# A change to a kernel

A Trainium2 kernel in Tile. Each change is traced through the code before it is run; then its result is given, and at the end why.

## The inputs

From the reference program:

~~~python
D_MODEL = 1024
BATCH = 1
SEQ = 512
DEPTH = 1
CTX_LEN = 256
GRID_W = 64
ATTN_HEADS = 8
ATTN_KV_HEADS = 2
ATTN_GROUP = ATTN_HEADS // ATTN_KV_HEADS
HEAD_DIM = 128
ROPE_AXIS_DIM = HEAD_DIM // 2
ROPE_THETA = 10000.0
Q_BLOCK = 128
GDN_HEADS = 8
GDN_DK = 128
GDN_DV = 128
GDN_CHUNK = 64
SHORT_CONV = 3
D_FF = 2816
FFN_CONV = 3
NORM_EPS = 1e-6
ATTN_Q_W = ATTN_HEADS * HEAD_DIM
ATTN_KV_W = ATTN_KV_HEADS * HEAD_DIM
GDN_QK_W = GDN_HEADS * GDN_DK
GDN_V_W = GDN_HEADS * GDN_DV
GDN_CONV_W = 2 * GDN_QK_W + GDN_V_W
IN_SPLITS = (ATTN_KV_W, ATTN_KV_W, GDN_CONV_W, 2 * GDN_HEADS, 2 * GDN_HEADS, ATTN_Q_W, GDN_V_W, 2 * D_MODEL)
CTX_COLS = 2 * ATTN_KV_W + GDN_CONV_W + 4 * GDN_HEADS
IN_COLS = CTX_COLS + ATTN_Q_W + GDN_V_W + 2 * D_MODEL
kernel_name = 'hybrid_gqa_gdn_convffn_prefix_block'
_drawn_inputs = setup_inputs
def setup_inputs(seed: int = 0) -> dict:
    key = jax.random.key(seed)
    ks = jax.random.split(key, 22)
    f32 = jnp.float32
    def dense(k, shape, fan_in, s=1.0):
        return s * (fan_in ** -0.5) * jax.random.normal(k, shape, f32)
    dt = jnp.exp(jax.random.uniform(ks[10], (DEPTH, 2, GDN_HEADS), f32,
                                    minval=math.log(1e-3), maxval=math.log(1e-1)))
    return {
        'x': jax.random.normal(ks[0], (BATCH, SEQ, D_MODEL), f32),
        'c': jax.random.normal(ks[1], (BATCH, D_MODEL), f32),
        'ctx': jax.random.normal(ks[2], (BATCH, CTX_LEN, D_MODEL), f32),
        'c_ctx': jax.random.normal(ks[3], (D_MODEL,), f32),
        'w_mod': dense(ks[4], (DEPTH, D_MODEL, 6 * D_MODEL), D_MODEL, 0.5),
        'b_mod': 0.02 * jax.random.normal(ks[5], (DEPTH, 6 * D_MODEL), f32),
        'w_in': dense(ks[6], (DEPTH, D_MODEL, IN_COLS), D_MODEL),
        'q_norm_w': 1.0 + 0.05 * jax.random.normal(ks[7], (DEPTH, HEAD_DIM), f32),
        'k_norm_w': 1.0 + 0.05 * jax.random.normal(ks[8], (DEPTH, HEAD_DIM), f32),
        'conv_qkv_w': dense(ks[9], (DEPTH, SHORT_CONV, GDN_CONV_W), SHORT_CONV),
        'a_log': jnp.log(jax.random.uniform(ks[11], (DEPTH, 2, GDN_HEADS), f32, minval=1.0, maxval=16.0)),
        'dt_bias': dt + jnp.log(-jnp.expm1(-dt)),
        'gdn_norm_w': 1.0 + 0.05 * jax.random.normal(ks[12], (DEPTH, GDN_DV), f32),
        'w_pa': dense(ks[13], (DEPTH, ATTN_Q_W, D_MODEL), ATTN_Q_W),
        'w_pd': dense(ks[14], (DEPTH, GDN_V_W, D_MODEL), GDN_V_W),
        'w_out': dense(ks[15], (DEPTH, D_MODEL, D_MODEL), D_MODEL),
        'w_up': dense(ks[16], (DEPTH, D_MODEL, 2 * D_FF), D_MODEL),
        'ffn_conv_w': dense(ks[17], (DEPTH, FFN_CONV, 2 * D_FF), FFN_CONV),
        'ffn_conv_b': 0.02 * jax.random.normal(ks[18], (DEPTH, 2 * D_FF), f32),
        'w_down': dense(ks[19], (DEPTH, D_FF, D_MODEL), D_FF),
        'final_norm_w': 1.0 + 0.05 * jax.random.normal(ks[20], (D_MODEL,), f32),
    }
def setup_inputs(seed=0):
    import zlib
    import numpy as np
    out = dict(_drawn_inputs(seed))
    spreads = {}
    factors = {'ctx': 5.821,
     'c_ctx': 3.131,
     'b_mod': 2.933,
     'q_norm_w': 8.0,
     'k_norm_w': 8.0,
     'gdn_norm_w': 8.0,
     'ffn_conv_b': 8.0}
    for name, (base, spread) in spreads.items():
        noise = np.random.default_rng([zlib.crc32(name.encode()), seed]).standard_normal(out[name].shape)
        drawn = base * np.exp(spread * noise) if base else spread * noise
        out[name] = jnp.asarray(drawn.astype(out[name].dtype))
    for name, factor in factors.items():
        out[name] = (out[name] * factor).astype(out[name].dtype)
    return out
~~~

## The kernel

This version passes the check below. Parts that the changes do not touch are left out, as marked.

~~~python
from contextlib import ExitStack
import concourse.bass as bass
import concourse.tile as tile
from concourse import mybir
F32 = mybir.dt.float32
F32R = mybir.dt.float32r
AF = mybir.ActivationFunctionType
ALU = mybir.AluOpType
AX = mybir.AxisListType
PSUM = bass.MemoryType.PSUM
DRAM = bass.MemoryType.DRAM
P = 128
D = 1024
# ... lines 14 to 17 left out
DFF = 2816
NFF = DFF // P
EPS = 1e-6
HD = 128
NH = 8
NP = 4
BIG = 1e30
NG, NX = 4, 1
NRM = "dve"
SOLVE = 2500000
POPS = (1, 3, 5, 7)
CHUNK, WK, W0, W1, RI, RS, RO = 1, 24, 66, 0, 3.0, 2.8, 2.0
# ... lines 30 to 35 stand in the diff
ORD = 'd4 g0 x0 x1 x2 x3 m0 x4 x5 x6 x7 x8 a1 x9 x10 x11 y0 b1 p0 m1 y1 p1 g2 p2 m2 y2 p3 g3 q4 m3 y3 r4 p5 p6 p7'
RK = 1.0
HB = 2
WS = [1.0, 1.0, 1.0]
WY = [2.0, 2.4, 0.8, 0.8, 1.0, 2.4]
TG = 1
WHB = 3
PMB = 1
XV, YV = 4, 0
NS = 2
MPA, MPD = .25, .14
DA = '203242'
# ... lines 48 to 67 left out
C_ID, C_ONE, C_MS, C_MI, C_TRI = 0, 128, 256, 512, 768
# ... lines 69 to 71 left out
def hybrid_layer_body(tc, x, ctxt, xT, consts, cols, rows, w_mod1, w_mod2, w_av, w_aq, w_cm, w_pa, w_pd, w_out,
                      w_up, w_down, outT, dbg=None):
    nc = tc.nc
    V, A, G, SP = nc.vector, nc.scalar, nc.gpsimd, nc.sync
    pinned = [False]
    class Ordered:
        def matmul(self, *a, **k):
            i = nc.tensor.matmul(*a, **k)
            return tc.keep_in_program_order(i) if pinned[0] else i
        def transpose(self, *a, **k):
            i = nc.tensor.transpose(*a, **k)
            return tc.keep_in_program_order(i) if pinned[0] else i
    T = Ordered()
    class Pairs(list):
        def __getitem__(self, i):
            if not isinstance(i, tuple):
                return list.__getitem__(self, i)
            return list.__getitem__(self, i[1] // 2)[:, i[1] % 2, i[2]]
    es = ExitStack()
# ... lines 91 to 98 stand in the diff
        else:
            (eng or V).tensor_scalar(out=out, in0=a, scalar1=s1, scalar2=s2, op0=op0, op1=op1)
# ... lines 101 to 107 stand in the diff
    def mm3(ps, wh, wl, xh, xl, k, n):
        T.matmul(ps, wh, xh, start=(k == 0), stop=False)
        T.matmul(ps, wh, xl, start=False, stop=False)
        T.matmul(ps, wl, xh, start=False, stop=(k == n - 1))
    def mm(ps, a, b, start=True, stop=True):
        T.matmul(ps, a, b, start=start, stop=stop)
    with es:
        cp = es.enter_context(tc.tile_pool(name="cp", bufs=1))
        dp = es.enter_context(tc.tile_pool(name="dp", bufs=1, space=DRAM))
        ws = es.enter_context(tc.tile_pool(name="ws", bufs=2))
        ps_es = ExitStack()
# ... lines 119 to 128 left out
        cr = es.enter_context(tc.tile_pool(name="cr", bufs=1, side="right"))
        cst = cr.tile([P, C_TRI], F32, name="cst")
        with sooner():
            SP.dma_start(cst[:, 0:C_MS], consts[:, 0:C_MS])
        ident = cst[:, C_ID:C_ID + 128]
        ones = cst[:, C_ONE:C_ONE + 128]
        msk_s = (cst[:, C_MS:C_MS + 128], cst[:, C_MS + 128:C_MS + 256])
# ... lines 136 to 138 left out
        with sooner():
            SP.dma_start(col, cols)
        for o in (8, 32):
            ts(col[:, S_BMOD + o:S_BMOD + o + 8], col[:, S_BMOD + o:S_BMOD + o + 8], 1.0, ALU.add)
        mhalf = cp.tile([P, 32], F32, name="mhalf")
        V.memset(mhalf, -0.5)
        half6 = cpad[:, S_END:S_END + 6]
        G.memset(half6, 0.5)
        epss = {v: cpad[:, S_END + 6 + i:S_END + 7 + i] for i, v in enumerate((1.0, 4.0, 512.0))}
        for v, t in epss.items():
            G.memset(t, v * EPS)
        mod = cr.tile([P, 48], F32, name="mod")
        modc = cp.tile([P, 16], F32, name="modc")
        def rsqrt(out, a, s, eps):
            n = a.shape[1]
            ts(out, a, s, ALU.mult, eps, ALU.add)
            tt(out, out, mhalf[:, 0:n], ALU.pow, G)
# ... lines 156 to 166 left out
        flat = lambda t: t.rearrange("p a b -> p (a b)")
        def load_w(src, nk=KT, pool=None, bufs=OH, n=None):
# ... lines 169 to 172 left out
            with first() if pool is None else ExitStack():
                SP.dma_start(raw[:, 0:n], src)
                act(hi[:, 0:n], raw[:, 0:n])
                tt(lo[:, 0:n], raw[:, 0:n], hi[:, 0:n], ALU.subtract, G if pinned[0] and POOLW else V)
            return hi, lo
        def gemm(ps, w, xh, xl, k0=0, n=KT, tot=KT):
            hi, lo = w
            for k in range(n):
                ks = slice(k * P, k * P + P)
                mm3(ps, hi[:, ks], lo[:, ks], xh[:, k0 + k, :], xl[:, k0 + k, :], k0 + k, tot)
        tdr = [dp.tile([P, NL], F32, name=f"tdr{i}") for i in range(2 * KT)]
        gdr = [dp.tile([P, NL], F32, name=f"gdr{i}") for i in range(NH)]
        gamdr = dp.tile([96, P], F32, name="gamdr")
        kTd = [dp.tile([P, NA], F32, name=f"kTd{i}") for i in range(NH)]
# ... lines 187 to 192 stand in the diff
        gam = cr.tile([P, 96], F32, name="gam")
        ngam = cp.tile([P, 96], F32, name="ngam")
        eg = cp.tile([P, 96], F32, name="eg")
        kdec = cp.tile([P, 96], F32, name="kdec")
        hks = [(cp if i else cr).tile([P, 6], F32, name=f"hk{i}") for i in range(NH)]
        glast = cp.tile([P, 96], F32, name="glast")
        qsc = [cp.tile([P, 8], F32, name=f"qsc{i}") for i in range(4)]
        rkk = [cp.tile([P, 6], F32, name=f"rkk{i}") for i in range(NH)]
        rkq = [cp.tile([P, 4], F32, name=f"rkq{i}") for i in range(NH)]
        hx_es = ExitStack()
        hxp = hx_es.enter_context(tc.tile_pool(name="hxp", bufs=1, side="right"))
        hxH = hxp.tile([P, KT, NL], F32R, name="hxH")
# ... lines 205 to 215 left out
        def gemm_steps(ps, w, xh, xl, n=KT, k0=0, tot=KT):
            hi, lo = w
            ch = chunk[0] * NL // ps.shape[1]
            for k in range(n):
                ks = slice(k * P, k * P + P)
# ... lines 221 to 226 left out
        def conv_taps(t1, tile_idx, ps, o, m):
            cw = col[:, S_CW + 3 * tile_idx:S_CW + 3 * tile_idx + 3]
            with first():
                act(t1[:, o:o + m], ps[:, 0:m], AF.Copy, scale=cw[:, 1:2])
                stt(t1[:, o + 1:o + m], ps[:, 0:m - 1], cw[:, 0:1], t1[:, o + 1:o + m], ALU.mult, ALU.add)
                stt(t1[:, o:o + m - 1], ps[:, 1:m], cw[:, 2:3], t1[:, o:o + m - 1], ALU.mult, ALU.add)
        def conv_silu(out, t1, n):
            with first():
                act(out[:, 0:n], t1[:, 0:n], AF.Tanh, scale=0.5)
                stt(out[:, 0:n], out[:, 0:n], 1.0, t1[:, 0:n], ALU.add, ALU.mult)
# ... lines 237 to 246 left out
        def tokens(h, part, src):
# ... lines 248 to 252 left out
            def piece(c0, m):
                pb = xbank()
                for i in range(m):
                    transpose(pb[:, i, :], src[:, (c0 + i) * P:(c0 + i + 1) * P])
                with first():
                    if part == 1:
                        act(o[:, c0 * P:(c0 + m) * P], flat(pb)[:, 0:m * P])
                    if part != 2:
                        for i in range(m):
                            act(pb[:, i, :], pb[:, i, :], AF.Square, accum_out=kss[:, c0 + i:c0 + i + 1])
                    if part == 2:
                        for i in range(c0, c0 + m):
                            act(o[:, i * P:(i + 1) * P], pb[:, i - c0, :], AF.Copy, scale=hks[h][:, i:i + 1])
            def finish():
                with first():
                    if part != 0:
                        SP.dma_start((None, ktd, vtd)[part][h], o)
                    if part != 2:
                        rr, q = (rkq, rkk)[part][h], (128.0, 1.0)[part]
                        act(rr, kss[:, 0:n], AF.Identity, scale=q, bias=epss[4 * q])
                        tt(rr, rr, mhalf[:, 0:n], ALU.pow, G)
                    if part == 1:
                        act(hks[h], kss[:, 0:n], AF.Identity, scale=0.25, bias=epss[1.0])
                        tt(hks[h], hks[h], half6, ALU.pow, G)
# ... lines 277 to 282 left out
        def defer(fn, age):
            late.append((tick[0] + age, fn))
        def flush(n=99):
            while late and n:
# ... lines 287 to 292 left out
        def head_out(h, part, o):
            if part != 2:
                SP.dma_start((qTd, kTd)[part][h], o[:, 0:(NL if part == 0 else NA)])
            defer(lambda: tokens(h, part, o), (AQ, age[0], age[0])[part])
        def z_proj(h):
            ps = mbank()
            yield from gemm_steps(ps, load_w(w_cm[24 + h]), hxH, hxL)
            with first():
                tz = stp.tile([P, 512], F32, name="tz", tag="t1", bufs=2)
                act(tz, ps, AF.Tanh, scale=0.5)
                o = cbuf()
                stt(o[:, 0:NL], tz, 1.0, ps, ALU.add, ALU.mult)
                SP.dma_start(szd[h], o[:, 0:NL])
        def gate_proj(c, pool=None):
            ps = mbank()
            yield from gemm_steps(ps, load_w(w_cm[32 + c]), hxH, hxL)
            with first():
                o = pool.tile([P, NL], F32, name="go", tag="gt", bufs=2) if pool else cbuf()
                act(o[:, 0:NL], ps, AF.Tanh, scale=0.5)
                SP.dma_start(tdr[c], o[:, 0:NL])
        def late_mods():
            cw = lmp[0].tile([P, D], F32, name="cw")
            ms = lmp[0].tile([P, 32], F32, name="ms")
            def row():
                return lmp[0].tile([P, D], F32, name="wl", tag="wl", bufs=2)
            SP.dma_start(cw, rows[R_C:R_END].partition_broadcast(P))
            th = row()
            act(th, cw, AF.Tanh, scale=0.5)
            stt(cw, th, 1.0, cw, ALU.add, ALU.mult)
            yield
            for j in range(24):
                wl = row()
                SP.dma_start(wl, w_mod2[j])
                tc.keep_in_program_order(V.scalar_tensor_tensor(out=wl, in0=wl, scalar=0.5, in1=cw, op0=ALU.mult, op1=ALU.mult,
                                                                accum_out=ms[:, j:j + 1]))
                if j % 8 == 7:
                    tt(mod[:, 9 + j:17 + j], ms[:, j - 7:j + 1], col[:, S_BMOD + 9 + j:S_BMOD + 17 + j], ALU.add)
                yield
        def gate_mods(pool, fs):
            two_rows = lambda: fs.tile([P, 2, D], F32, name="wl2", tag="ot")
            cw = pool.tile([P, D], F32, name="cw2")
            ms = pool.tile([P, 8], F32, name="ms2")
            SP.dma_start(cw, rows[R_C:R_END].partition_broadcast(P))
            th = two_rows()
            act(th[:, 0], cw, AF.Tanh, scale=0.5)
            stt(cw, th[:, 0], 1.0, cw, ALU.add, ALU.mult)
            yield
            for j in range(0, 8, 2):
                wl = two_rows()
                SP.dma_start(wl, w_mod2[24 + j:26 + j].rearrange("j p d -> p j d"))
                yield
                for i in range(2):
                    tc.keep_in_program_order(V.scalar_tensor_tensor(out=wl[:, i], in0=wl[:, i], scalar=0.5, in1=cw, op0=ALU.mult,
                                                                    op1=ALU.mult, accum_out=ms[:, j + i:j + i + 1]))
                yield
            tt(mod[:, 40:48], ms, col[:, S_BMOD + 40:S_BMOD + 48], ALU.add)
        lm_es, lmp, mods, mcount = ExitStack(), [], late_mods(), [0.0]
        def more_mods(rate):
            mcount[0] += rate
            while mcount[0] >= 1:
                mcount[0] -= 1
                next(mods, None)
# ... lines 355 to 363 left out
        with m1_es:
# ... lines 365 to 368 left out
            def ordered_load(out, in_):
                i = SP.dma_start(out, in_)
                if LPIN:
                    tc.keep_in_program_order(i)
            hw = []
            for op in LORD.split():
                i = int(op[1])
                with sooner():
# ... lines 377 to 383 left out
                    else:
                        xs.append(m1.tile([P, 2, D], F32, name="xs", tag="in", bufs=WB))
# ... lines 386 to 391 left out
            with sooner():
                ordered_load(tabs.rearrange("p a b -> p (a b)"), consts[:, C_COS:C_END])
                ordered_load(wrow, rows[0:512].partition_broadcast(P))
            SP.dma_start(cst[:, C_MS:C_TRI], consts[:, C_MS:C_TRI])
            cs = m1.tile([P, 16], F32, name="cs")
            act(cs, col[:, S_C:S_C + 16], AF.Tanh, scale=0.5)
            stt(cs, cs, 1.0, col[:, S_C:S_C + 16], ALU.add, ALU.mult)
# ... lines 399 to 403 left out
            for i in range(3):
                for t in range(2):
                    act(hxH[:, 6:8, :].rearrange("p a b -> p (a b)"), xs[i][:, t, :], AF.Square, accum_out=ss[:, 2 * i + t:2 * i + t + 1])
                sl = slice(2 * i, 2 * i + 2)
                rsqrt(rs[:, sl], ss[:, sl], 1.0 / D, EPS)
# ... lines 409 to 411 left out
            wsl = lambda k: slice(k * P, k * P + P)
            def gemv(nb, k0=0, k1=KT):
# ... lines 414 to 416 left out
                for k in range(k0, k1):
                    wm, j = wms[2 * nb + k // 4], k % 2
                    if k >= int(FKS[nb]):
                        mm(ps[0:2], cs[:, 2 * k:2 * k + 2], wm[:, k % 4, :], False, k == KT - 1)
                        continue
                    if j == 0:
# ... lines 423 to 425 left out
                        tt(wml, wm[:, k % 4:k % 4 + 2, :], wmh, ALU.subtract, G if k % 4 == 0 and str(nb) in GN else V)
# ... lines 427 to 431 left out
            def mod_cols(nb, mrow):
# ... lines 433 to 435 left out
                ks = slice(2 * nb, 2 * nb + 2)
                p4 = pst.rearrange("p (s k) r -> p s k r", s=2)
                for j, md in enumerate((mod, modc)):
                    tt(m2(md, 0)[:, :, ks], p4[:, :, :, j], m2(col, S_BMOD)[:, :, ks], ALU.add)
                    tt(m2(md, 0)[:, :, ks], p4[:, :, :, 2 + j], m2(md, 0)[:, :, ks], ALU.add)
# ... lines 441 to 443 left out
            def x_cols(j):
# ... lines 445 to 452 left out
                else:
                    V.tensor_copy(dst, pt)
            def modulate(kp):
                for (hh, hl, md, pair), st in zip(sides, stash):
                    n = hh.shape[2]
                    hfs = []
                    for a in range(2):
                        k = 2 * kp + a
                        hf = m1.tile([P, n], F32, name="hf", tag="hf%d" % n, bufs=HB)
                        if n == NL or YV:
                            ts(hf, st[kp][:, a, :], md[:, 8 + k:9 + k], ALU.mult, md[:, k:k + 1], ALU.add,
                               G if YV == 2 and n < NL else V)
                        else:
                            act(hf, st[kp][:, a, :], AF.Identity, scale=md[:, 8 + k:9 + k], bias=md[:, k:k + 1])
# ... lines 467 to 471 left out
            def early_proj(k, heads=slice(0, NS)):
# ... lines 473 to 481 left out
            V.memset(wz.bitcast(F32), 0.0)
# ... lines 483 to 486 left out
            def step(what, i):
# ... lines 488 to 505 left out
                elif what in "qr":
                    early_proj(i, slice(0, 1) if what == "q" else slice(1, NS))
# ... lines 508 to 522 left out
        def decays(g1):
            rowt = g1.tile([P, 32], F32, name="rowt")
            SP.dma_start(rowt, rows[R_A:R_C].partition_broadcast(P))
            trt = g1.tile([P, 2, P], F32, name="trt")
            SP.dma_start(flat(trt), consts[:, C_TRI:C_COS])
# ... lines 528 to 536 left out
            for d in range(2):
                act(v4(beta)[:, d], psc[:, :, d * 8:d * 8 + 8].rearrange("p c h -> p h c"), AF.Tanh, scale=0.5)
                tt(v4(da)[:, d], psc[:, :, 16 + d * 8:24 + d * 8].rearrange("p c h -> p h c"),
                   rowt[:, 16 + d * 8:24 + d * 8].unsqueeze(2).to_broadcast([P, 8, 6]), ALU.add)
            ts(beta, beta, 1.0, ALU.add, 0.5, ALU.mult)
            act(rowt[:, 0:16], rowt[:, 0:16], AF.Exp)
            act(e1, da, AF.Abs)
            act(e1, e1, AF.Exp, scale=-1.0)
            ts(s1, e1, 2.0, ALU.add)
            V.reciprocal(s1, s1)
            tt(s1, s1, e1, ALU.mult)
            tt(s2, s1, s1, ALU.mult)
            ts(pl, s2, 1.0 / 15, ALU.mult)
            for c in (13, 11, 9, 7, 5, 3):
                stt(pl, pl, 1.0 / c, s2, ALU.add, ALU.mult)
            stt(pl, pl, 1.0, s1, ALU.add, ALU.mult)
            ts(pl, pl, 2.0, ALU.mult)
            stt(da, da, 0.0, pl, ALU.max, ALU.add)
            for d in range(2):
                tt(v4(da)[:, d], v4(da)[:, d], rowt[:, d * 8:d * 8 + 8].unsqueeze(2).to_broadcast([P, 8, 6]), ALU.mult)
# ... lines 557 to 564 left out
            V.tensor_copy(gam, pg[:, 0:96])
            ts(ngam, gam, -1.0, ALU.mult)
            act(eg, gam, AF.Exp)
            tt(kdec, pg[:, 128:224], gam, ALU.subtract)
            act(kdec, kdec, AF.Exp)
            act(glast, pg[:, 128:224], AF.Exp)
            yield
            pgt = xbank()[0:96, 0, :]
            T.transpose(pgt, gam, ident)
            gsb = g1.tile([96, P], F32, name="gsb")
            V.tensor_copy(gsb, pgt)
            SP.dma_start(gamdr, gsb)
# ... lines 577 to 586 left out
        with kv_es:
# ... lines 588 to 593 left out
            for (o, ti, r) in ((kA, 0, R_KW), (kB, 1, R_KS), (qA, 0, R_QW), (qB, 1, R_QS)):
                tt(v3(o), v3(tabs[:, ti, :]), wrow[:, r:r + 128].unsqueeze(1).to_broadcast([P, 4, 128]), ALU.mult, G if TG else V)
            def rope(out, src, ta, tb, tmp):
                tt(v3(out), v3(src), ta.unsqueeze(1).to_broadcast([P, 2, 128]), ALU.mult)
                b4 = tb.rearrange("p (a two f) -> p a two f", two=2, f=32)
                for hf in range(2):
                    for h in range(2):
                        s5 = src[:, h * 128:h * 128 + 128].rearrange("p (a two f) -> p a two f", two=2, f=32)
                        o5 = tmp[:, h * 128:h * 128 + 128].rearrange("p (a two f) -> p a two f", two=2, f=32)
                        tt(o5[:, :, hf, :], s5[:, :, 1 - hf, :], b4[:, :, hf, :], ALU.mult)
                tt(out, out, tmp, ALU.add)
            def columns(blk, t, qt, pt=None):
# ... lines 606 to 609 left out
                ts_ = slice(t * P, t * P + P)
                hi, lo = (KH, KL) if blk == 0 else (QH[blk - 2], QL[blk - 2])
                split(hi[:, :, ts_], lo[:, :, ts_], pt)
            pend, dec = [], decays(kvp)
            pinned[0] = KPIN
            psc = next(dec)
            for blk in range(6):
# ... lines 617 to 621 left out
                for t in range(6 if blk < 2 else 4):
# ... lines 623 to 625 left out
                    sl = slice(tk * P, tk * P + P)
                    for k in range(KT):
                        hi, lo = w2[k // wk]
                        wsl = slice((k % wk) * wn, (k % wk) * wn + wn)
# ... lines 630 to 634 left out
                    if (blk, t) in DAT:
                        next(dec, None)
                    if blk == 1:
                        split(VH[:, t, :], VL[:, t, :], pq[:, 0:256])
                        V.tensor_copy(psc[:, t, :], pq[:, 256:288])
                        continue
# ... lines 641 to 666 left out
            for i in range(FQ):
                next(fillA, None)
            pinned[0] = False
        tb_es.close()
        with at_es:
            at2 = at_es.enter_context(tc.tile_pool(name="at2", bufs=1, reuse_waits="tile"))
            aps = at_es.enter_context(tc.tile_pool(name="aps", bufs=1, space=PSUM, reuse_waits="tile"))
            def scores(h, t):
                sl = slice(t * P, t * P + P)
                pS = aps.tile([P, 1024], F32, name="pS", tag="pS")
                for (c0, n) in ((0, 512), (512, 256)):
                    o, kh, kl = pS[:, c0:c0 + n], KH[:, h // 4, c0:c0 + n], KL[:, h // 4, c0:c0 + n]
# ... lines 679 to 685 left out
            def norm(pm, r):
                if NRM == "act":
                    act(pm, pm, AF.Copy, scale=r)
                else:
                    ts(pm, pm, r, ALU.mult, eng=G if NRM == "pool" else V)
            def probs(h, t, pm):
                if t == 0:
                    hold["ao"] = at2.tile([P, NL], F32, name="ao", tag="ao", bufs=2)
                if t % 2 == 0:
                    hold["PH"] = at2.tile([P, 6, 256], F32R, name="PH", tag="PH", bufs=2)
                    hold["PL"] = at2.tile([P, 6, 256], F32R, name="PL", tag="PL", bufs=2)
                ao, PH, PL = hold["ao"], hold["PH"], hold["PL"]
                sl = slice((t % 2) * P, (t % 2) * P + P)
# ... lines 699 to 703 left out
                def values():
                    po = abank()[:, 0:256]
                    vs = slice((h // 4) * 128, (h // 4) * 128 + 128)
# ... lines 707 to 711 left out
                    if t == 3:
                        SP.dma_start(atd[h], ao)
                return values if t % 2 == 1 else None
            def softmax(h, t, pS):
                mx = at2.tile([P, 4], F32, name="mx", tag="mx", bufs=4)
                pm = at2.tile([P, NA], F32, name="pm", tag="pm", bufs=3)
                sc = qsc[h // 2][:, 2 * t + h % 2:2 * t + h % 2 + 1]
                with sooner():
                    V.tensor_reduce(out=mx[:, 0:1], in_=pS[:, 0:NA], axis=AX.X, op=ALU.max)
                    stt(mx[:, 1:2], mx[:, 0:1], -1.0, sc, ALU.mult, ALU.mult)
                    act(pm, pS[:, 0:NA], AF.Exp, scale=sc, bias=mx[:, 1:2], accum_out=mx[:, 2:3])
                with first():
# ... lines 724 to 729 stand in the diff
                pS, pms, pv = scores(0, 0), {}, None
                yield F0
                for u in range(U + 2):
                    if u < U:
                        pms[u] = softmax(*at(u), pS)
                    if u + 1 < U:
                        pS = scores(*at(u + 1))
                    yield F1
                    if pend:
                        columns(*pend.pop(0), xbank()[:, 0:2, :])
# ... lines 740 to 745 stand in the diff
                    yield F3
                    pv = nxt
            pinned[0] = PIN
            for n in attend():
                for _ in range(n):
                    next(fillA, None)
            for _ in fillA:
                pass
            chunk[0] = CHUNK
            pinned[0] = False
        ge = ExitStack()
# ... lines 757 to 759 left out
        with early():
# ... lines 761 to 764 left out
            for t in (TTm, Tm):
                G.memset(t, 0.0)
# ... lines 767 to 771 left out
        def gdn_prep(p, eng=G):
            kT = gq.tile([P, 2, NA], F32, name="kT", align_bytes=2048, tag="kT", bufs=2)
            for hh in range(2):
                SP.dma_start(kT[:, hh, :], kTd[2 * p + hh])
            g = gq.tile([P, 32], F32, name="g", tag="g", bufs=2)
            gT = gq.tile([P, 32], F32, name="gT", tag="gT", bufs=2)
            V.memset(g[:, 24:32], 0.0)
            for d in range(2):
                for hh in range(2):
                    r0 = d * 48 + (2 * p + hh) * 6
                    u = slice(12 * d + 6 * hh, 12 * d + 6 * hh + 6)
                    stt(g[:, u], beta[:, r0:r0 + 6], -1.0, rkk[2 * p + hh], ALU.mult, ALU.mult)
                    tt(g[:, u], g[:, u], rkk[2 * p + hh], ALU.mult)
            V.transpose(gT, g)
# ... lines 786 to 791 stand in the diff
                    SP.dma_start(D.rearrange("p a b -> p (a b)"),
                                 gamdr[r0:r0 + 6, :].rearrange("a b -> (a b)").partition_broadcast(P))
                    tt(D, D, msk_s[d].unsqueeze(1).to_broadcast([P, 6, P]), ALU.add, eng)
                    for c in range(6):
                        act(D[:, c, :], D[:, c, :], AF.Exp, scale=-1.0, bias=gam[:, r0 + c:r0 + c + 1])
                tt(NN[:, u, :], NN[:, u, :], Gb, ALU.add, eng)
            return [kT, gT, NN]
        def gdn_solve(pre, eng):
            kT, gT, NN = pre
            for hh in range(2):
                for (c0, n) in ((0, 4), (4, 2)):
                    pb = gks.tile([P, 4, P], F32, name="pk", tag="pk")
                    for i in range(n):
                        sl = slice((c0 + i) * P, (c0 + i + 1) * P)
                        mm(pb[:, i, :], kT[:, hh, sl], kT[:, hh, sl])
                    u = slice(hh * 6 + c0, hh * 6 + c0 + n)
                    with sooner():
                        tt(NN[:, u, :], NN[:, u, :], pb[:, 0:n, :], ALU.mult)
                    yield
            with solver():
                q4 = lambda nm: gq.tile([P, 32, 32], F32, name=nm, align_bytes=2048, tag="q4", bufs=3)
                C = q4("C")
                for b in range(4):
                    sb = slice(32 * b, 32 * b + 32)
                    V.transpose(C[sb, :, 12:24].rearrange("p j u -> p u j"), NN[sb, :, sb])
                    act(C[sb, :, 0:12], NN[sb, :, sb].rearrange("p u j -> p j u"))
                G.memset(C[:, :, 24:32], 0.0)
                X = q4("X")
                V.transpose(flat(X), flat(C))
                tt(X, X, gT.unsqueeze(2).to_broadcast([P, 32, 32]), ALU.mult)
                R = q4("R")
                G.memset(R, 0.0)
                G.memset(flat(R)[:, 0:1024:33], 1.0)
                if True:
                    for j in range(31):
# ... lines 827 to 829 left out
                        tt(pv, X[:, j, j + 1:32].unsqueeze(2).to_broadcast([P, m, n]),
                           R[:, j:j + 1, 0:n].to_broadcast([P, m, n]), ALU.mult, eng)
                        tt(R[:, j + 1:32, 0:n], R[:, j + 1:32, 0:n], pv, ALU.add, eng)
            pre.append(R)
        def gdn_solved(pre, keep, part=None):
            put = tc.keep_in_program_order if keep else lambda i: i
            with solver():
                if part != 1:
                    kT, gT, NN, R = pre
                    put(V.tensor_tensor(out=R, in0=R, in1=gT.unsqueeze(2).to_broadcast([P, 32, 32]), op=ALU.mult))
                if part != 0:
                    R = pre.pop()
                    pre += [gq.tile([P, 32, 32], F32, name=nm, align_bytes=2048, tag="q4", bufs=3) for nm in ("o_tr", "o_nt")]
                    for o, r in zip(pre[3:], (R, R.rearrange("p i k -> p k i"))):
                        put(V.transpose(o.rearrange("p u s -> p s u"), r))
        def gdn_inv(p, pre):
            kT, gT, NN, o_tr, o_nt = pre
            w3 = lambda t, c: flat(t)[:, 0:384].rearrange("p (u c) -> p u c", c=c)
            q = lambda a: slice(32 * a, 32 * a + 32)
            AB = ((0, 0, 1), (1, 1, 0), (0, 2, 3), (1, 3, 2))
            TOP = ((0, 1), (3, 2))
            HV = ((slice(0, 64), slice(64, 128)), (slice(64, 128), slice(0, 64)))
            us = (slice(0, 12), slice(12, 24))
            TT, TN = (o_tr, o_nt), (o_nt, o_tr)
            pys = [w3(pbank(), 32) for _ in AB]
            for u in range(12):
                for (d, a, b), py in zip(AB, pys):
                    mm(py[q(a), u, :], NN[q(b), u, q(a)], TT[d][q(b), 12 * d + u, :])
            with sooner():
                for i, ((d, a, b), py) in enumerate(zip(AB, pys)):
                    (V.tensor_copy if i % 2 else act)(Y1[q(a)], py[q(a)])
                for d, b in ((0, 2), (0, 3), (1, 0), (1, 1), (0, 0), (0, 1), (1, 2), (1, 3)):
                    G.tensor_copy(TTm[q(b), d, :, q(b)], TT[d][q(b), us[d], :])
# ... lines 863 to 869 left out
            with sooner():
                for (d, e, f), pz in zip(AB, pzs):
                    (act if e % 2 else V.tensor_copy)(TTm[q(e), d, :, q(f)], pz[q(e)])
                for d in range(2):
                    a, b = TOP[d]
                    V.transpose(Tm[q(b), :, 32 * (a % 2):32 * (a % 2) + 32], TTm[q(a), d, :, q(b)])
            yield WY[1]
            for hh in range(2):
                pys = [w3(pbank(), 64) for _ in range(2)]
                for u in range(6):
                    for d in range(2):
                        sA, sB = HV[d]
                        mm(pys[d][sA, u, :], NN[sB, hh * 6 + u, sA], TTm[sB, d, hh * 6 + u, sB])
                with sooner():
                    for d in range(2):
                        sA, sB = HV[d]
                        (V.tensor_copy if d else act)(Y2[hh][sA], pys[d][sA])
# ... lines 887 to 898 left out
        def gdn_load(p):
# ... lines 900 to 902 left out
            for hh in range(2):
                h = 2 * p + hh
                SP.dma_start(flat(vtok[:, 6 * hh:6 * hh + 6, :]), vtd[h])
                SP.dma_start(flat(ktok[:, 6 * hh:6 * hh + 6, :]), ktd[h])
                SP.dma_start(qT[:, hh, :], qTd[h])
            return qT, ktok, vtok
        def gdn_scan(p, pre, seqs, nxt):
# ... lines 910 to 915 left out
            def decay_mask(c):
                M2 = gpool[0].tile([P, 2, 2, P], F32, name="M2", tag="M2", bufs=4)
                for d in range(2):
                    for hh in range(2):
                        SP.dma_start(M2[:, d, hh, :], gamdr[cidx(d, hh, c), :].partition_broadcast(P))
                    tt(M2[:, d], M2[:, d], msk_i[d].unsqueeze(1).to_broadcast([P, 2, P]), ALU.add, G)
                    for hh in range(2):
                        kc = cidx(d, hh, c)
                        act(M2[:, d, hh, :], M2[:, d, hh, :], AF.Exp, bias=ngam[:, kc:kc + 1])
                return M2
            def intra(c):
                M2 = masks[c]
# ... lines 928 to 930 left out
                for d in range(2):
                    tt(M2[:, d], pb[:, 0:2, :], M2[:, d], ALU.mult)
                return M2
            masks = {c: decay_mask(c) for c in (4, 3, 5, 2)}
            PTs = {}
            for st in range(6):
# ... lines 937 to 948 left out
                for d in range(2):
                    c = seq[d][st]
                    if S[d] is not None:
                        r = gpool[0].tile([P, 2, P], F32, name="r", tag="r", bufs=2)
                        for hh in range(2):
                            u = hh * 6 + c
                            kc = cidx(d, hh, c)
                            stt(r[:, hh, :], pks[d][:, hh, :], eg[:, kc:kc + 1], vtok[:, u, :], ALU.mult, ALU.subtract)
# ... lines 957 to 965 left out
                for d in range(2):
                    c = seq[d][st]
                    if st < 5:
                        dk = gpool[0].tile([P, 2, P], F32, name="dk", tag="dk", bufs=2)
                        for hh in range(2):
                            kc = cidx(d, hh, c)
                            act(dk[:, hh, :], pds[d][:, hh, :], AF.Copy,
                                scale=kdec[:, kc:kc + 1])
                    if lat:
                        dl = gpool[0].tile([P, 2, P], F32, name="dl", tag="dl", bufs=6)
                        V.tensor_copy(dl, pds[d][:, 0:2, :])
# ... lines 977 to 979 left out
                    if st < 5:
# ... lines 981 to 986 left out
                        else:
                            for hh in range(2):
                                kc = cidx(d, hh, c)
                                stt(Sn[:, hh, :], S[d][:, hh, :], glast[:, kc:kc + 1], pu[:, hh, :], ALU.mult, ALU.add)
                    if lat:
# ... lines 992 to 994 left out
                        for hh in range(2):
                            kc = cidx(d, hh, c)
                            if st < 4:
                                act(oacc[:, hh, c - 2, :], pq[:, hh, :], AF.Copy, scale=eg[:, kc:kc + 1])
                            else:
                                stt(oacc[:, hh, c - 2, :], pq[:, hh, :], eg[:, kc:kc + 1], oacc[:, hh, c - 2, :], ALU.mult, ALU.add)
# ... lines 1001 to 1006 left out
                if st >= 4:
                    for d in range(2):
# ... lines 1009 to 1014 left out
                        tt(oacc[:, :, c - 2, :], oacc[:, :, c - 2, :], pe[:, 0:2, :], ALU.add)
            hold[p] = oacc
        def gdn_out(p):
# ... lines 1018 to 1023 left out
            for hh in range(2):
                tt(f[:, 4 * hh:4 * hh + 4], rqh(p, hh), rqh(p, hh), ALU.mult)
            tt(f, f, oss, ALU.mult)
            rsqrt(f, f, 1.0 / HD, EPS)
            for hh in range(2):
                tt(f[:, 4 * hh:4 * hh + 4], f[:, 4 * hh:4 * hh + 4], rqh(p, hh), ALU.mult)
# ... lines 1030 to 1032 left out
            for hh in range(2):
                sz = gpool[0].tile([P, NL], F32, name="sz", tag="sz", bufs=2)
                SP.dma_start(sz, szd[2 * p + hh])
# ... lines 1036 to 1038 left out
                stt(sz, flat(pb), gwh, sz, ALU.mult, ALU.mult)
                if p < 2:
                    SP.dma_start(gdr[2 * p + hh], sz)
# ... lines 1042 to 1045 left out
        def gsplit(h):
            if h % 2 == 0:
                if h < 4:
                    ts_ = [gq.tile([P, 32, 32], F32R, name="g_s", align_bytes=2048, tag="q4", bufs=3) for _ in range(2 if h == 0 else 1)]
                    if h == 2:
                        ts_.append(gq.tile([P, 12, P], F32R, name="g_n", align_bytes=2048, tag="NN", bufs=2))
                elif h == 4:
                    ts_ = [gq.tile([P, 12, P], F32R, name="g_n", align_bytes=2048, tag="NN", bufs=2),
# ... lines 1054 to 1058 left out
                ts_ = [flat(t) for t in ts_]
# ... lines 1060 to 1063 left out
        def gdn_reload():
            yield from gdn_out(2)
            for h in range(4):
                sz = gpool[0].tile([P, NL], F32, name="sz", tag="sz", bufs=2)
                SP.dma_start(sz, gdr[h])
# ... lines 1069 to 1073 left out
        with early():
            pre = gdn_prep(0, V if P0 else G)
        pas_es, y_es, yt = ExitStack(), ExitStack(), []
        gpool, ready = [], []
        def filler():
# ... lines 1079 to 1088 left out
            while late:
# ... lines 1090 to 1094 left out
            def load_at(pool, h0):
# ... lines 1096 to 1100 left out
                for i in range(4):
                    gt = atA.tile([P, NL], F32, name="gt", tag="gt", bufs=2)
                    SP.dma_start(gt, atd[h0 + i])
# ... lines 1104 to 1110 left out
            next(mods)
            atB = pas_es.enter_context(tc.tile_pool(name="atB", bufs=1, side="right", reuse_waits="tile"))
            load_at(atB, 4)
            def finish_pa(c, pa):
                ga = atA.tile([P, 512], F32, name="ga", tag="gt", bufs=2)
                SP.dma_start(ga, tdr[c])
                stt(ga, ga, 1.0, pa, ALU.add, ALU.mult)
                SP.dma_start(tdr[c], ga)
# ... lines 1119 to 1126 left out
            def finish_pd(c, pd):
                yH, yL = yt
                gd = yp.tile([P, 512], F32, name="gd", tag="gd", bufs=2)
                SP.dma_start(gd, tdr[KT + c])
                ga = yp.tile([P, 512], F32, name="ga", tag="ga", bufs=2)
                SP.dma_start(ga, tdr[c])
                stt(gd, gd, 1.0, pd, ALU.add, ALU.mult)
                tt(gd, gd, ga, ALU.add, G)
                act(yH[:, c, :], gd, AF.Copy, scale=0.5)
# ... lines 1136 to 1141 left out
        def head_steps(ps, w, xs, h):
            ks = slice(h * P, h * P + P)
            mm3(ps, w[0][:, ks], w[1][:, ks], xs[h][0], xs[h][1], h, NH)
        def head_gemm(ps, w, xs, rate):
            for h in range(NH):
                while xs[h] is None:
# ... lines 1148 to 1151 left out
        def paired(w, c, xs, finish, rate):
            two = [(mbank(), load_w(w[c + i])) for i in range(2)]
            for h in range(NH):
                while xs[h] is None:
# ... lines 1156 to 1164 left out
        def weave(g, rate):
            for w in g:
                count[0] += rate * (w or 1)
                while count[0] >= 1.0:
                    count[0] -= 1.0
                    next(fill, None)
        def both(a, b):
            for w in a:
                next(b, None)
# ... lines 1174 to 1181 left out
        weave(gdn_solve(pre, G if 0 in SPOOL else V), RK)
        gdn_solved(pre, False)
        weave(wait(W0), 1.0)
        def stage(p, pre, nxt):
            inv = gdn_inv(p, pre)
            if nxt is not None:
                yield from both(inv, gdn_solve(nxt, G if p + 1 in SPOOL else V))
            else:
                yield from inv
        for p in range(NP):
# ... lines 1192 to 1195 left out
            while not gpool or len(ready) < 2 * p + 2:
                next(fill)
# ... lines 1198 to 1202 left out
        next(last)
# ... lines 1204 to 1212 left out
        for c in range(KT):
            SP.dma_start(x1[c], xT[:, c, :])
        with ExitStack() as fe:
            fs = fe.enter_context(tc.tile_pool(name="fs", bufs=1, reuse_waits="tile"))
            HT = NL // 2
            half = lambda i: slice(i * HT, i * HT + HT)
# ... lines 1219 to 1221 left out
            def add_sq(c, i):
                sq = fs.tile([P, HT], F32, name="sq", tag="sq", bufs=2)
                act(sq, x1[c][:, half(i)], AF.Square)
                if c == 0:
                    V.tensor_copy(acc[i], sq)
                elif c < KT - 1:
                    tt(acc[i], acc[i], sq, ALU.add)
# ... lines 1229 to 1376 left out
def _layout(i):
# ... lines 1378 to 1408 left out
    qw, kw = np.asarray(i["q_norm_w"])[0], np.asarray(i["k_norm_w"])[0]
# ... lines 1410 to 1444 left out
~~~

## The check

Each version is built for the chip and then run in the instruction-level simulator with its race detector on. The run must end, and the outputs must be finite and agree with the reference within bounds. A version can fail by a data race, a semaphore race, a deadlock, NaN or inf, wrong values, a read of memory that it has not written, or a refusal by the build. The simulator fills memory that was never written with NaN and refuses most reads of bytes that still belong to an earlier tile. Tile gives a tile its slot at its first write; tiles of one tag take their slots in the order in which the code first writes them, while other ready work may be reordered; a deadlock over slots is found when the kernel is built.

## Change 1, to the kernel above

~~~diff
--- before.py
+++ after.py
@@ -30,6 +30,7 @@
 RI0 = 2.4
 NB = 6 - NX
 POOLW = 0
+ND, DN = 4, 2
 KV = 10
 GN = ''
 FKS = '4466'
@@ -91,8 +92,15 @@
     def dump(name, ap):
         if dbg is not None and name in dbg:
             SP.dma_start(dbg[name], ap)
+    strict = [False]
+    def put(i):
+        return tc.keep_in_program_order(i) if strict[0] else i
+    def in_order(fn, *a):
+        strict[0] = True
+        fn(*a)
+        strict[0] = False
     def tt(out, a, b, op, eng=None):
-        (eng or V).tensor_tensor(out=out, in0=a, in1=b, op=op)
+        put((eng or V).tensor_tensor(out=out, in0=a, in1=b, op=op))
     def ts(out, a, s1, op0, s2=None, op1=None, eng=None):
         if op1 is None:
             (eng or V).tensor_scalar(out=out, in0=a, scalar1=s1, scalar2=None, op0=op0)
@@ -101,7 +109,7 @@
     def stt(out, a, s, b, op0, op1):
         V.scalar_tensor_tensor(out=out, in0=a, scalar=s, in1=b, op0=op0, op1=op1)
     def act(out, a, f=AF.Copy, **kw):
-        A.activation(out, a, f, **kw)
+        put(A.activation(out, a, f, **kw))
     def split(hi, lo, src):
         act(hi, src)
         tt(lo, src, hi, ALU.subtract)
@@ -187,6 +195,7 @@
         qTd = [dp.tile([P, NL], F32, name=f"qTd{i}") for i in range(NH)]
         ktd = [dp.tile([P, NA], F32, name=f"ktd{i}") for i in range(NH)]
         vtd = [dp.tile([P, NA], F32, name=f"vtd{i}") for i in range(NH)]
+        nnd = [dp.tile([P, 6 * P], F32, name=f"nnd{i}") for i in range(ND)]
         szd = [dp.tile([P, NL], F32, name=f"szd{i}") for i in range(NH)]
         atd = [dp.tile([P, NL], F32, name=f"atd{i}") for i in range(NH)]
         beta = cr.tile([P, 96], F32, name="beta")
@@ -724,6 +733,37 @@
                     V.reciprocal(mx[:, 3:4], mx[:, 2:3])
                     norm(pm, mx[:, 3:4])
                 return pm
+            def decays():
+                NN = at2.tile([P, 6, P], F32, name="NN0")
+                Gb = at2.tile([P, 6, P], F32, name="Gb0")
+                rows6 = lambda d, h: slice(d * 48 + h * 6, d * 48 + h * 6 + 6)
+                def masks(D, d, h):
+                    SP.dma_start(D.rearrange("p a b -> p (a b)"),
+                                 gamdr[rows6(d, h), :].rearrange("a b -> (a b)").partition_broadcast(P))
+                    tt(D, D, msk_s[d].unsqueeze(1).to_broadcast([P, 6, P]), ALU.add, G)
+                def decay(D, d, h, c0):
+                    for c in range(c0, c0 + DN):
+                        kc = rows6(d, h).start + c
+                        act(D[:, c, :], D[:, c, :], AF.Exp, scale=-1.0, bias=gam[:, kc:kc + 1])
+                def merge(h):
+                    tt(NN, NN, Gb, ALU.add, G)
+                    SP.dma_start(nnd[h], NN.rearrange("p a b -> p (a b)"))
+                for h in range(ND):
+                    yield 0, lambda: masks(NN, 0, h)
+                    yield 0, lambda: masks(Gb, 1, h)
+                    yield 1, lambda: None
+                    for D, d in ((NN, 0), (Gb, 1)):
+                        for c in range(0, 6, DN):
+                            yield 1, lambda: decay(D, d, h, c)
+                    yield 0, lambda: merge(h)
+            pieces, left = decays(), [0.0]
+            def decay_pieces():
+                left[0] += 1
+                while left[0] > 0:
+                    share, fn = next(pieces, (99, None))
+                    left[0] -= share
+                    if fn:
+                        in_order(fn)
             def attend():
                 U = 4 * NH
                 at = lambda u: (u // 4, u % 4)
@@ -740,6 +780,7 @@
                     nxt = None
                     if 0 < u <= U:
                         nxt = probs(*at(u - 1), pms.pop(u - 1))
+                        decay_pieces()
                     yield F2
                     if pv is not None:
                         pv()
@@ -786,6 +827,9 @@
             NN = gq.tile([P, 12, P], F32, name="NN", align_bytes=2048, tag="NN", bufs=2)
             for hh in range(2):
                 u = slice(6 * hh, 6 * hh + 6)
+                if 2 * p + hh < ND:
+                    SP.dma_start(flat(NN[:, u, :]), nnd[2 * p + hh])
+                    continue
                 Gb = gq.tile([P, 6, P], F32, name="Gb", tag="Gb", bufs=1)
                 for d, D in ((0, NN[:, u, :]), (1, Gb)):
                     r0 = d * 48 + p * 12 + hh * 6
~~~

### Trace

1. The diff, hunk by hunk.
 - `ND, DN = 4, 2`: new constants.
 - `strict`, `put`, `in_order`: a flag that passes `tt` and `act` instructions through `tc.keep_in_program_order`.
 - `act` gains the same `put`.
 - `nnd`: four DRAM tiles [128, 768] in `dp`.
 - Attention phase: `decays()`, `decay_pieces()`, SBUF tiles `NN0` and `Gb0` [128, 6, 128] F32 in `at2`. They read `gamdr`, `gam`, `msk_s`.
 - `attend`: one `decay_pieces()` call per `probs`.
 - `gdn_prep`: heads below 4 load `nnd[2p+hh]` and skip the mask and exp work.
 - No PSUM bank or explicit semaphore is touched.

2. Names. `def decays()` rebinds the earlier `def decays(g1)` in the same function, since `with` opens no scope. Does the old caller break? `pend, dec = [], decays(kvp)` runs inside `with kv_es:`, before the new def executes, and holds an already built generator. The later caller is `pieces, left = decays(), [0.0]`, with no argument. Each call meets its own definition. `gdn_solved` binds its own local `put`, and its lambda form still works. In the new generator, `D` is local through `for D, d in ...` and is not read earlier there. The global D = 1024 is unaffected.

3. Late binding. The lambdas close over `h`, `D`, `d`, `c`. Could they see a later value? `decay_pieces` does `share, fn = next(pieces, (99, None))` and then `in_order(fn)` before the next `next`, so the generator is still suspended at that yield. For h=0, D=NN, c=2 the call is `decay(NN, 0, 0, 2)`, covering columns 2 and 3. Nothing is stored for later.

4. Count of calls. A head costs 0+0+1 for the masks and the empty piece, then 2×3 decay pieces at 1 each, then a merge at 0: 7 units.
 - Call 1: left=1; masks d=0, masks d=1, empty piece; left=0.
 - Calls 2 to 4: NN columns 0-1, 2-3, 4-5. Calls 5 to 7: Gb likewise.
 - Call 8: merge(0), both masks of head 1, empty piece.
 - Call 15 does merge(1), call 22 merge(2). Call 28 is the last exp of head 3.
 - Call 29: merge(3) at share 0, left still 1, then (99, None) makes it −98.
 - Calls 30 to 32: left is −97, −96, −95, so the loop does not run.
 `U = 4 * NH` = 32 and the guard `0 < u <= U` gives 32 calls. The driver `for n in attend()` exhausts the generator. All four `nnd` tiles are therefore written in the trace before `gdn_prep(0)`.

5. Arithmetic. The old row base is `d * 48 + p * 12 + hh * 6`, and with h = 2p+hh that is d·48 + h·6, as in `rows6`. For h=3, d=1 the base is 66 and the last column is 71, against gdn_prep's 48+12+6 = 66 for p=1, hh=1. The mask add, `scale=-1.0`, the `gam` bias column and the final NN+Gb sum match. Direction 0 stays in NN and direction 1 in Gb, as in `((0, NN[:, u, :]), (1, Gb))`. The DRAM row is 6·128 = 768 floats, and `flat(NN[:, u, :])` has 768 per partition, in the same (chunk, column) order.

6. Sources, now read earlier. `gam` is in `cr` and is written by `V.tensor_copy(gam, pg[:, 0:96])`. `gamdr` is written by `SP.dma_start(gamdr, gsb)`. Has that been traced before attention? The old generator's tiles come from `kvp`, entered in the `kv_es` phase, and it advances through `if (blk, t) in DAT: next(dec, None)`. The value of DAT is left out. The `gsb` tile needs its pool open, and that block ends before `with at_es:`, which supports completion there without printing it. `msk_s` is `cst` columns 512 to 767, loaded by `SP.dma_start(cst[:, C_MS:C_TRI], ...)` long before, in a tile of exactly C_TRI = 768 columns.

7. Reuse of NN0 and Gb0 across heads. Merge(0) adds on GPSIMD and its DMA reads NN. Call 8 then issues a DMA overwriting NN. The Trainium skill's page "DMA: Bandwidth & Descriptors" says that two DMAs through the same engine are not ordered and that a dependent transfer must wait for the first one's completion semaphore. Both touch the same tracked tile, and Tile generates that write-after-read wait. Gb's overwrite likewise waits for the merge add that reads it. ScalarE exps wait on the GPSIMD mask add by the same tracking, and merge waits on all twelve exps.

8. DRAM round trip. `nnd[h]` is a pool tile written once and read once. The read in `gdn_prep` is traced later and names the same tile, so the read-after-write wait exists even under `with early():`, which may raise priority but cannot remove a dependency.

9. Operands. The new GPSIMD adds use SBUF only, so the ban on PSUM for that engine is respected. The exps are SBUF to SBUF with a [128,1] bias. The DMAs are F32 to F32 and need no cast. Exp was already in use in softmax.

10. Could the kept order make a cycle? Kept pieces are traced in dependency order: mask, exp, merge. Between heads, NN's next DMA waits for the earlier store. The two new tiles have their own names and are allocated once, so no slot waits for a release inside the loop. Pinned matmuls never read NN0 or Gb0. ScalarE may stall on a mask, but the mask needs only a DMA and GPSIMD. How the builder mixes kept and free instructions is not printed, and no wait from the chain back to a later instruction is visible.

11. `gdn_prep` after `continue`. For p=0 and 1, `Gb` is not allocated; for p=2 and 3 both heads take the old path, with `Gb` first written there. `NN` keeps tag "NN", bufs=2, and is fully written: slices 0:6 and 6:12 by two loads. `gdn_solve` then multiplies those bytes by `pb`. The two removed `eng` adds took no other wait with them that a reader needs.

12. Space. `at2` grows by 2·6·128·4 = 6144 bytes per partition during attention. The other live pools are partly left out, so the total cannot be formed. This remains the main way to a refusal.

13. Weighing. Values, counts and orders agree. The riskiest new access is the `nnd` load in `gdn_prep`, closed by `SP.dma_start(nnd[h], ...)` in merge, reached for h=3 at call 29 of 32. What remains open is the 6 KiB in `at2` and the kept order against unseen priorities. The forecast is that the version should pass.

Verdict before the run: it passes the check (chance of passing: 83 in 100).

### Result

The version passed the check.

## Why change 1 passed

A near version produced NaN or inf:

~~~text
NonfiniteError: nnd3_146 has 98304 nan elements, 100%
~~~

From that version to this one:

~~~diff
--- before.py
+++ after.py
@@ -751,5 +751,5 @@
                 for h in range(ND):
                     yield 0, lambda: masks(NN, 0, h)
-                    yield 1, lambda: masks(Gb, 1, h)
+                    yield 0, lambda: masks(Gb, 1, h)
                     yield 1, lambda: None
                     for D, d in ((NN, 0), (Gb, 1)):
@@ -773,5 +773,4 @@
                     if u < U:
                         pms[u] = softmax(*at(u), pS)
-                        decay_pieces()
                     if u + 1 < U:
                         pS = scores(*at(u + 1))
@@ -782,4 +781,5 @@
                     if 0 < u <= U:
                         nxt = probs(*at(u - 1), pms.pop(u - 1))
+                        decay_pieces()
                     yield F2
                     if pv is not None:
~~~

The easiest place to break is the budget of `decay_pieces()`: nothing drains `pieces` after attention, so every `merge(h)` must be reached within its 32 calls. Each call adds 1 to `left` and runs pieces until their shares use it up.

In this version a head costs 0+0+1 for the masks and the empty piece, 6×1 for the exps and 0 for the merge, 7 units in all. The merges come at calls 8, 15, 22 and 29, so `SP.dma_start(nnd[h], ...)` is issued for all four heads with three calls to spare. The line that keeps this right is `yield 0, lambda: masks(Gb, 1, h)`.

The near version, with `yield 1` on that line, costs 8 units a head. Its merges fall at calls 9, 17, 25 and 33. Its call stood under `if u < U:`, which also gives 32 calls, so moving the call changes no count. Call 33 never happens, so `nnd[3]` is never stored, yet `gdn_prep(1)` loads it because `2 * p + hh < ND` holds for head 3.

The message fits exactly: `nnd3_146` has 98304 NaN elements, which is 128×768, the whole tile, and only the last head's. The deciding rule is the share arithmetic in the code, joined to the checker's rule that unwritten memory is NaN. Tile orders accesses that are traced; it cannot supply a store that was never traced.

The trace in hindsight. The forecast was right. Step 4 decided it: 7 units a head, merge(3) at call 29 of 32, then −98, all of which recount correctly. Step 8 adds that each load follows its store, and step 13 names that same `nnd` access as the riskiest. One detail of step 6 is false: `C_MS` is 256 and `C_MI` is 512, so `msk_s` is `cst` columns 256 to 511, not 512 to 767. The slip is harmless, because the load of `cst[:, C_MS:C_TRI]` covers columns 256 to 767. 

Step 6 rested on left-out lines for the completion of `gamdr` and `gam` before attention, and step 12 could not form the space total. The pass settles for the build and simulator that these sources were ready, that the 6144 bytes in `at2` fit, and that the kept order makes no slot deadlock. The trace named no second fault. A run on a chip was not run.

To carry over. When work is moved into a generator that a fixed number of calls advances and nothing drains afterwards, add up the shares per item and find the call that reaches the last item's store. Compare that call with the number of calls, for every buffer that is read later.
